# A change to a kernel

A Trainium2 kernel in raw Bass. Each change is traced through the code before it is run; then its result is given, and at the end why.

## The inputs

From the reference program:

~~~python
D_MODEL = 1024
BATCH = 1
SEQ = 512
DEPTH = 1
N_MIXERS = 2
N_META = 16
FOX_HEADS = 16
FOX_HEAD_DIM = D_MODEL // FOX_HEADS
FOX_Q_BLOCK = 128
HGRN_EXPAND = 128
HGRN_HEADS = D_MODEL // HGRN_EXPAND
HGRN_DK = HGRN_EXPAND
HGRN_DV = D_MODEL // HGRN_HEADS
HGRN_CHUNK = 64
FFN_HIDDEN = -(-8 * D_MODEL // (3 * 256)) * 256
N_FOX = (DEPTH + N_MIXERS - 1) // N_MIXERS
N_HGRN = DEPTH // N_MIXERS
EPS = 1e-6
GLA_HEADS = 4
GLA_DK = D_MODEL // 2 // GLA_HEADS
GLA_DV = D_MODEL // GLA_HEADS
GLA_GATE_RANK = 16
GLA_GATE_TAU = 16.0
GLA_CHUNK = 64
GLA_IN = 2 * GLA_HEADS * GLA_DK + GLA_HEADS * GLA_DV + GLA_GATE_RANK + GLA_HEADS * GLA_DV
MLA_HEADS = 8
MLA_NOPE = 128
MLA_ROPE = 64
MLA_V = D_MODEL // MLA_HEADS
MLA_Q_LORA = D_MODEL // 4
MLA_KV_LORA = D_MODEL // 8
MLA_IN = MLA_Q_LORA + MLA_KV_LORA + MLA_ROPE
MLA_SCALE = (MLA_NOPE + MLA_ROPE) ** -0.5
ROPE_THETA = 10000.0
Q_BLOCK = 128
MOE_GROUPS = 8
MOE_PER_GROUP = 8
MOE_EXPERTS = MOE_GROUPS * MOE_PER_GROUP
def setup_inputs(seed=0):
    out = dict(first_inputs(seed))
    for name, value in second_inputs(seed + 1).items():
        if name != "x":
            out[name + "_2"] = value
    return out
def setup_inputs(seed=0):
    import zlib
    import numpy as np
    out = dict(_drawn_inputs(seed))
    spreads = {}
    factors = {'attn_norm': 3.454, 'fox_q_norm': 5.936, 'fox_k_norm': 4.235, 'ffn_norm': 4.125}
    for name, (base, spread) in spreads.items():
        noise = np.random.default_rng([zlib.crc32(name.encode()), seed]).standard_normal(out[name].shape)
        drawn = base * np.exp(spread * noise) if base else spread * noise
        out[name] = __import__('jax').numpy.asarray(drawn.astype(out[name].dtype))
    for name, factor in factors.items():
        out[name] = (out[name] * factor).astype(out[name].dtype)
    return out
~~~

## The kernel

This version passes the check below. Parts that the changes do not touch are left out, as marked.

~~~python
from contextlib import ExitStack
import concourse.bass as bass
from concourse import mybir
F32 = mybir.dt.float32
F32R = mybir.dt.float32r
I32 = mybir.dt.int32
U32 = mybir.dt.uint32
ALU = mybir.AluOpType
ACT = mybir.ActivationFunctionType
AX = mybir.AxisListType.X
P = 128
EPS = 1e-6
NEG = -1e30
W_SLOTS = 2
CK_SLOTS = 4
# ... lines 16 to 21 left out
        self.eng, self.sem, self.n = eng, sem, 0
# ... lines 23 to 27 left out
    def link(self, ins):
        self.inc(ins)
        self.wait()
# ... lines 31 to 33 left out
def program(nc, x, meta_tokens, attn_norm, ffn_norm, final_norm, fox_w_in, fox_b_f, fox_q_norm, fox_k_norm,
            fox_w_out, ffn_w_in, ffn_w_out, attn_norm_2, ffn_norm_2, final_norm_2, gla_w_in, gla_w_gate,
            gla_b_gate, gla_out_norm, gla_w_o, moe_w_group, moe_w_expert, moe_w1, moe_w3, moe_w2, out):
    _, SEQ, D = x.shape
    META = meta_tokens.shape[0]
    T = SEQ // P
    KD = D // P
    HEADS = fox_b_f.shape[1]
    HD = D // HEADS
    HA = HD + 2
    FH = ffn_w_out.shape[1]
    FT = FH // P
    GH = 4
    GK = gla_w_gate.shape[2] // GH
    GV = gla_out_norm.shape[1]
    RANK = gla_w_gate.shape[1]
    QK = GH * GK
    CH = 64
# ... lines 52 to 65 left out
    with ExitStack() as ctx:
        def sb(name, cols, dt=F32):
            return ctx.enter_context(nc.sbuf_tensor(name, [P, cols], dt))
        def sem(name):
            return ctx.enter_context(nc.semaphore(name))
        ps = ctx.enter_context(nc.psum_tensor("ps", [P, 8 * 512], F32))
        def bank(b, n=1):
            return ps[:, b * 512:(b + n) * 512]
        def with_halves(name, cols, at, n):
            plain = sb(name, cols)
            return plain, nc.alloc_sbuf_tensor_at(name + "_halves", [P, n], F32R, offset=nc.sbuf_base - 4 * (cols - at))
        wring, wsplit = with_halves("wring", W_SLOTS * 4096 + CK_SLOTS * 1024, W_SLOTS * 4096, CK_SLOTS * 1024)
        big, bigr = with_halves("big", 16384, 0, 16384)
        xres_t = sb("xres", T * D)
        hT_t, hTr = with_halves("hT", KD * SEQ, 0, KD * SEQ)
        xn_t = sb("xn", T * D)
# ... lines 82 to 93 stand in the diff
        strict = sb("strict", P)
        ones = sb("ones", P)
        amask = sb("amask", P)
        gmask = sb("gmask", P)
        ss = sb("ss", 8)
        rstd = sb("rstd", 8)
        ssq = sb("ssq", 9 * HEADS)
        rsq = sb("rsq", 9 * HEADS)
        zf = sb("zf", 5 * HEADS)
# ... lines 103 to 107 left out
        rinv = sb("rinv", 64)
        decay = sb("decay", GH * NCH)
        ssg = sb("ssg", 3 * GH * T)
        half = sb("half", 2 * GH)
        alrT = xn_t[:, 0:SEQ]
        reset = xn_t[:, SEQ:2 * SEQ]
        xres = xres_t[:, :].rearrange("p (t d) -> p t d", t=T)
# ... lines 115 to 121 stand in the diff
        metan = big[0:META, D:2 * D]
        at = [0]
        def part(n):
            at[0] += n
            return arena[:, at[0] - n:at[0]]
        qa = [part(T * HA).rearrange("p (t d) -> p t d", t=T) for _ in range(2)]
        ka = [part(T * HA).rearrange("p (t d) -> p t d", t=T) for _ in range(2)]
        kam = [part(HA) for _ in range(2)]
        QT = [part(SEQ) for _ in range(2)]
        KT = [part(META + SEQ) for _ in range(2)]
        Pb = [part(META + SEQ) for _ in range(3)]
# ... lines 133 to 138 stand in the diff
        act_h = [bigr[:, f * SEQ:(f + 1) * SEQ] for f in range(FA)]
        act_l = [bigr[:, (FA + f) * SEQ:(FA + f + 1) * SEQ] for f in range(FA)]
        hTl_first = [bigr[:, (k // 2) * 4 * D + 3 * D + (k % 2) * SEQ:(k // 2) * 4 * D + 3 * D + (k % 2 + 1) * SEQ] for k in range(KD)]
        hTl_later = [bigr[:, 12288 + k * SEQ:12288 + (k + 1) * SEQ] for k in range(KD)]
        qT = big[:, 0:2048].rearrange("p (h s) -> p h s", h=GH)
        kT = big[:, 2048:4096].rearrange("p (h s) -> p h s", h=GH)
        gz = big[:, 4096:6144].rearrange("p (h s) -> p h s", h=GH)
# ... lines 146 to 154 left out
        St = arena[:, 4096:6144].rearrange("p (h b v) -> p h b v", h=GH, b=2)
        s_w = [sem(f"weights_in_{i}") for i in range(W_SLOTS)]
        s_hi = sem("chunk_high_half")
        s_lo = sem("chunk_low_half")
        s_ck = sem("chunk_used")
        s_hf = sem("halves_summed")
        s_act = sem("hidden_split")
# ... lines 162 to 168 stand in the diff
        s_pool = sem("pool_self")
        s_ms = sem("mean_square_ready")
        s_pw = sem("root_taken")
        s_dve = sem("dve_self")
        s_act = sem("act_self")
        s_ss = sem("squares_summed")
        s_xn = sem("normed")
        s_tp = sem("transposed")
        s_tpA = sem("transposed_out_act")
        s_tpD = sem("transposed_out_dve")
        s_mB = sem("proj_done")
        s_eA = sem("proj_out_act")
        s_eD = sem("proj_out_dve")
        s_mg = sem("gate_proj_done")
# ... lines 183 to 186 left out
        s_rs = sem("head_rstd")
        s_hr = sem("head_roots")
# ... lines 189 to 257 left out
        W0 = fox_w_in[0].rearrange("(k p) n -> p k n", p=P)
        WO = fox_w_out[0].rearrange("(k p) n -> p k n", p=P)
        WI = ffn_w_in[0].rearrange("(k p) n -> p k n", p=P)
        W2 = ffn_w_out[0].rearrange("(k p) n -> p k n", p=P)
        WG = gla_w_in[0].rearrange("(k p) n -> p k n", p=P)
        WGO = gla_w_o[0].rearrange("(k p) n -> p k n", p=P)
        tiles, tile_at, tile_ready, tile_release = [], {}, {}, {}
        slot_count = [0] * W_SLOTS
# ... lines 266 to 277 stand in the diff
                    chunks.append((name, c) if cols == 512 else (name, None))
                    if ends is None or c < k - 1 and cols == 512:
                        n_ck[0] += 1
# ... lines 281 to 306 stand in the diff
        wo_end = len(chunks)
        n_ck[0] -= CK_SLOTS - 1
        n_out = 8
        halves = [(0, FA), (FA, FT)]
        out_tiles = {}
        for f0, f1 in halves:
            for j in range(f0 // 2, f1 // 2):
                add_tile(f"in{j}", 512, [(0, KD, 0, WI[:, :, j * 256:(j + 1) * 256]),
                                         (0, KD, 256, WI[:, :, FH + j * 256:FH + (j + 1) * 256])], ends=(s_mH, 2 * (j + 1)))
            for j in range(2):
                n_out += 4
                out_tiles[f0, j] = []
                for a in range(f0, f1, 8):
                    n = min(8, f1 - a)
                    add_tile(f"out{j}_{a}", 512, [(0, n, 0, W2[:, a:a + n, j * 512:(j + 1) * 512])],
                             ends=(s_mO, n_out) if a + n == f1 else None)
# ... lines 323 to 326 left out
        for name, c0, n in (("a", 2 * QK + D, 1), ("q", 0, 1), ("k", QK, 1), ("v", 2 * QK, 2), ("r", 2 * QK + D + RANK, 2)):
            for j in range(n):
# ... lines 329 to 333 left out
                cols = RANK if name == "a" else 512
                parts = [(0, KD, 0, WG[:, :, c0 + j * 512:c0 + j * 512 + cols])]
# ... lines 336 to 342 left out
        for j in range(2):
            add_tile(f"gwo{j}", 512, [(0, KD, 0, WGO[:, :, j * 512:(j + 1) * 512])],
                     ends=(s_mO, n_out + 4 * (j + 1)))
# ... lines 346 to 352 left out
        def chunk_views(c):
            name, k = chunks[c]
            src = tile_at[name] if k is None else tile_at[name][:, k, :]
            o = (c % CK_SLOTS) * 1024
            if k is None:
                n = src.shape[1] * src.shape[2]
                return (src,) + tuple(wsplit[:, o + i * 512:o + i * 512 + n].rearrange("p (k n) -> p k n", k=src.shape[1]) for i in range(2))
            return src, wsplit[:, o:o + 512], wsplit[:, o + 512:o + 1024]
        for end in (wo_end, ffn_end, len(chunks)):
            last_together(end)
# ... lines 363 to 369 stand in the diff
            if c == attn_end:
                act.wait_ge(s_mg, 2 * T)
            if c == gla_end:
                act.wait_ge(s_mr, 2 * T)
            act.copy(hi, src).then_inc(s_hi, 1)
        def low_half(pool, c):
            src, hi, lo = chunk_views(c)
            pool.wait_ge(s_hi, c + 1)
            pool.tensor_tensor(lo, src, hi, ALU.subtract).then_inc(s_lo, 1)
        F_ACT = [2 * KD - 1, 2 * KD + 5, 3 * KD + 1, 3 * KD + 5]
        F_POOL = [2 * KD + 4, 3 * KD, 3 * KD + 4]
# ... lines 381 to 385 left out
        def evacs(units, u):
            return sum(v[3] == units[u][3] for v in units[:u + 1])
# ... lines 388 to 446 left out
        sidx = sb("sidx", E_SLOTS, I32)
        @block.sync
        def _(sp):
            for t in range(T):
                sp.dma_start(xres[:, t, :], x[0, t * P:(t + 1) * P, :]).then_inc(s_x[t], 16)
            for w, (slot, dmas, release) in enumerate(tiles):
# ... lines 453 to 459 stand in the diff
                    sp.wait_ge(s_gu, last)
                for g, src in enumerate((W1, W3)):
                    sp.dma_start(w13[:, g, :, :].rearrange("p k n -> p (k n)"), src[e]).then_inc(s_e13[j], 16)
            def down_in(e, j, last=None):
                _, w2 = eslot(j)
                if last is not None:
                    sp.wait_ge(s_my, last)
                sp.dma_start(w2.rearrange("p k n -> p (k n)"), WW2[e]).then_inc(s_e2[j], 16)
# ... lines 468 to 470 left out
            sp.wait_ge(s_go, GH * T)
            sp.dma_start(rtw[:, :, 0:GROUPS], moe_w_group[0].rearrange("(k p) n -> p k n", p=P)).then_inc(s_rtw, 16)
            sp.dma_start(rtw[:, :, GROUPS:NR], moe_w_expert[0].rearrange("(k p) n -> p k n", p=P)).then_inc(s_rtw, 16)
# ... lines 474 to 476 left out
            sp.wait_ge(*tile_release["gwo0"])
            gate_up_in(2, 2)
            sp.wait_ge(*tile_release["gwo1"])
            gate_up_in(3, 3)
            sp.wait_ge(s_mO, out_done)
            gate_up_in(4, 4)
            gate_up_in(5, 5)
            sp.wait_ge(s_rt, 1)
            for e in range(2, 5):
                down_in(e, e)
            sp.wait_ge(s_hnd, 16 * T)
            sp.wait_ge(s_tab, 1)
# ... lines 489 to 494 left out
            sp.wait_ge(s_tabs, 2)
            n_over = sp.value_load(ovf_i[0:1, SPILL:SPILL + 1], min_val=0, max_val=SPILL)
            with sp.If(n_over > 0):
                with sp.Fori(0, n_over) as i:
                    sp.wait_ge(s_my, i + EXPERTS)
# ... lines 500 to 502 left out
            sp.wait_ge(s_fin, 1)
            for t in range(T):
                sp.wait_ge(s_fin, t + 1)
                sp.dma_start(out[0, t * P:(t + 1) * P, :], xres[:, t, :]).then_inc(s_out, 16)
            sp.wait_ge(s_out, 16 * T)
# ... lines 508 to 529 stand in the diff
                squared[0] += 1
                wait(act, s_ss, n - 1)
# ... lines 532 to 553 stand in the diff
                act.activation(scr[n % 2][0:rows, :], src, ACT.Square).then_inc(s_sqh, 1)
            def proj_out(tile):
                for u, (name, j, t, eng) in enumerate(unitsB):
                    if eng == "A" and (name, j) == tile:
# ... lines 558 to 590 stand in the diff
                act.wait_ge(s_qkt, 3 * h + i + 1)
                if h >= 2 and i == 0:
                    act.wait_ge(s_S, T * (h - 1))
                dst, gain, n = ((QT[h % 2][0:HA, :], qgain, SEQ), (KT[h % 2][0:HA, META:META + SEQ], kgain, SEQ),
                                (KT[h % 2][0:HA, 0:META], kgain, META))[i]
                act.activation(dst, bank(QB)[0:HA, 0:n], ACT.Copy, scale=gain[0:HA, :]).then_inc(s_qkA, 1)
# ... lines 597 to 604 left out
            def pt_out(s):
# ... lines 606 to 610 left out
                act.copy(PT[s % 2][:, P:P * (i + 2)], ps[:, PTB + P:PTB + P * (i + 2)]).then_inc(s_ptA, 1)
            act.wait_ge(s_rs, 9)
# ... lines 613 to 622 left out
            for t in range(T):
                act.wait_ge(s_eg, T + t + 1)
                act.activation(qkvg[:, t, 3 * D:], qkvg[:, t, 3 * D:], ACT.Sigmoid).then_inc(s_sig, 1)
# ... lines 626 to 652 left out
            def gla_proj_out(kind):
                for u, (name, j, t, eng) in enumerate(unitsG):
                    if name == kind:
                        act.wait_ge(s_mG, u + 1)
                        if name == "q":
                            act.activation(qT[:, t, :], bank(u % 8), ACT.Copy, scale=float(GK) ** -0.5).then_inc(s_gA, 1)
                        else:
                            act.activation(gz[:, t, :], bank(u % 8), ACT.Identity, bias=bgate[:, t:t + 1]).then_inc(s_gA, 1)
            def factors(h):
                act.wait_ge(s_gdv, 3 * h + 1)
                act.activation(tmp1, tmp1, ACT.Exp).then_inc(s_gac, 1)
                act.wait_ge(s_gac, 7 * h + 1)
                act.activation(tmp1, tmp1, ACT.Ln, bias=1.0).then_inc(s_gac, 1)
# ... lines 666 to 668 left out
                act.activation(Ex[0], D1, ACT.Exp, scale=1 / TAU).then_inc(s_gac, 1)
                act.activation(Ex[1], D1, ACT.Exp, scale=-1 / TAU).then_inc(s_gac, 1)
                act.activation(Ex[2], gg[:, h, :], ACT.Exp, scale=1 / TAU).then_inc(s_gac, 1)
                act.activation(Ex[3], D2, ACT.Exp, scale=1 / TAU).then_inc(s_gac, 1)
                act.activation(decay[:, h * NCH:(h + 1) * NCH].rearrange("p (c a) -> p c a", a=1),
                               gg[:, h, :].rearrange("p (c s) -> p c s", c=NCH)[:, :, CH - 1:CH],
                               ACT.Exp, scale=1 / TAU).then_inc(s_gac, 1)
# ... lines 676 to 683 left out
            for h in range(GH):
                act.wait_ge(s_gU, 2 * h + 1)
                act.copy(kst[:, h, :, :], bank(h).rearrange("p (t d) -> p t d", t=T)).then_inc(s_kst, 1)
# ... lines 687 to 707 left out
            act.activation(xw[:, T:2 * T], xw[:, T:2 * T], ACT.Exp).then_inc(s_rte, 1)
            def xT_out(b, j):
                act.wait_ge(s_mx1, b + 1)
                wait(act, s_gu, b - 1)
                act.copy(xeT[j % 2].rearrange("p k c -> p (k c)"), bank(j % 2)[:, 0:KD * C]).then_inc(s_mxA, 1)
# ... lines 713 to 717 left out
            def y_out(b, j):
# ... lines 719 to 721 left out
                act.copy(ye[j % 2][:, 0:512], bank(6 + j % 2)[0:C, :]).then_inc(s_myA, 1)
# ... lines 723 to 739 left out
            with act.If(n_over > 0):
                with act.Fori(0, n_over) as i:
                    act.wait_ge(s_mx1, i + (EXPERTS + 1))
                    act.copy(xeT[0].rearrange("p k c -> p (k c)"), bank(0)[:, 0:KD * C]).then_inc(s_mxA, 1)
# ... lines 744 to 748 left out
                    act.copy(ye[0][:, 0:512], bank(6)[0:C, :]).then_inc(s_myA, 1)
# ... lines 750 to 753 left out
        def _(pe):
            def transposes(n, ready, added=0):
                if added:
                    pe.wait_ge(s_res, added)
                for t in range(T):
                    pe.wait_ge(*ready(t))
                    for k in range(KD):
                        last = pe.transpose(bank(k)[:, t * P:(t + 1) * P], xn[:, t, k * P:(k + 1) * P], ident[:, :])
# ... lines 762 to 768 stand in the diff
                return pe.matmul(out, lhs[0], rhs[0], start=False, stop=stop)
            def chunk(name, k):
                c = chunk_at[name] + (k or 0)
                pe.wait_ge(s_lo, c + 1)
                return chunk_views(c)[1:]
# ... lines 774 to 813 stand in the diff
                for t in range(T):
                    o = b[:, t * H:(t + 1) * H]
                    pe.matmul(o, ones[0:META, :], zf[0:META, T * H:(T + 1) * H], start=True, stop=False)
                    for j in range(t):
                        pe.matmul(o, ones[:, :], zf[:, j * H:(j + 1) * H], start=False, stop=False)
# ... lines 819 to 840 stand in the diff
            banks_free(unitsB, s_eA, s_eD)
            NS = HEADS * T
            def qk(h, i):
                if i == 0:
                    pe.wait_ge(s_stage, h + 1)
# ... lines 846 to 883 left out
            def gate_step(s):
# ... lines 885 to 894 left out
                if k == KD - 1:
                    last.then_inc(s_mg, 1)
# ... lines 897 to 932 left out
            def out_projection(n, name):
                for j in range(2):
                    output_sums(j, [(f"{name}{j}", k, (hTh[k], hTl_later[k]), (lambda k=k: halves_ready(n, k)) if j == 0 else lambda: None)
                                    for k in range(KD)],
                                lambda: pe.wait_ge(s_tpD, KD * (n + 1) + 1) if j else None, together=j == 1)
# ... lines 938 to 995 left out
            for c in range(NCH):
                t, r = divmod(c, 2)
                rows = slice(r * CH, (r + 1) * CH)
                for h in range(GH):
# ... lines 1000 to 1005 left out
                    if r == 0:
                        if t >= 2:
                            pe.wait_ge(s_go, (t - 2) * GH + (h | 1) + 1)
                        last = pe.matmul(o, atm[:, h, t, :], gv[:, t, h * GV:(h + 1) * GV], start=(h % 2 == 0), stop=False,
                                         skip_group_check=True)
# ... lines 1011 to 1062 left out
            def A(b, j, n):
# ... lines 1064 to 1139 left out
        def _(dve):
# ... lines 1141 to 1145 left out
            def tp_out(n, gain):
                for k in range(KD):
                    dve.wait_ge(s_tpA, KD * n + k + 1)
                    lo = (hTl_later if n else hTl_first)[k]
                    if gain is not None:
                        dve.scalar_tensor_tensor(out=lo, in0=bank(k), scalar=gain[:, k:k + 1], in1=hTh[k], op0=ALU.mult,
                                                 op1=ALU.subtract).then_inc(s_tpD, 1)
                    else:
                        dve.tensor_tensor(lo, bank(k), hTh[k], ALU.subtract).then_inc(s_tpD, 1)
            def whole_hT(lows, which=range(KD)):
                for k in which:
                    dve.tensor_tensor(hT[:, k, :], hTh[k], lows[k], ALU.add).then_inc(s_hf, 1)
            def normed_tile(t, n_ss):
# ... lines 1159 to 1189 stand in the diff
                    dve.wait_ge(s_eD, evacs(unitsB, u))
                    dve.scalar_tensor_tensor(out=zt[:, :], in0=zf[:, :], scalar=-1.0, in1=zf[:, :], op0=ALU.mult, op1=ALU.min).then_inc(s_lf, 1)
                    dve.wait_ge(s_lf, 3)
                    dve.scalar_tensor_tensor(out=zf[:, :], in0=zf[:, :], scalar=0.0, in1=zt[:, :], op0=ALU.min, op1=ALU.subtract).then_inc(s_lf, 1)
                elif name == "c":
                    n = T * H
                    me.link(dve.memset(cc[:, :], 0.0))
                    dve.tensor_copy(cc[:, 0:n], b[:, 0:n])
# ... lines 1198 to 1203 stand in the diff
                        dve.tensor_reduce(ssq[0:rows, n * H:(n + 1) * H], scr[n % 2][0:rows, :].rearrange("p (h d) -> p h d", h=H),
                                          AX, ALU.add).then_inc(s_rs, 1)
                    dve.wait_ge(s_rs, 9)
                    dve.tensor_scalar(ssq[:, :], ssq[:, :], 1.0 / HD, EPS, ALU.mult, ALU.add).then_inc(s_rs, 1)
                    dve.wait_ge(s_hr, 2)
                    me.link(dve.tensor_tensor(newton, rsq[:, :], rsq[:, :], ALU.mult))
# ... lines 1210 to 1221 stand in the diff
                i = s % T
                n = META + P * (i + 1)
                dve.wait_ge(s_S, s + 1)
                me.link(dve.tensor_tensor(sbank(s, n - P, n), sbank(s, n - P, n), amask[:, :], ALU.add))
                me.link(dve.tensor_reduce(mxn[:, s:s + 1], sbank(s, 0, n), AX, ALU.max))
                dve.tensor_scalar(mxn[:, 64 + s:65 + s], mxn[:, s:s + 1], -1.0, None, ALU.mult).then_inc(s_mx, 1)
            def attn_out(s):
# ... lines 1229 to 1231 left out
                dve.tensor_scalar(xn[:, i, h * HD:(h + 1) * HD], bank(OB)[:, 0:HD], rinv[:, s:s + 1], None, ALU.mult).then_inc(s_o, 1)
            def gate_out(g):
                j, t = divmod(g, T)
                dve.wait_ge(s_mg, g + 1)
                dve.tensor_copy(qkvg[:, t, 3 * D + j * 512:3 * D + (j + 1) * 512], bank(GB)).then_inc(s_eg, 1)
# ... lines 1237 to 1250 left out
            for t in range(T):
                dve.wait_ge(s_sig, t + 1)
                dve.tensor_tensor(xn[:, t, :], xn[:, t, :], qkvg[:, t, 3 * D:], ALU.mult).then_inc(s_og, 1)
# ... lines 1254 to 1264 left out
            def norm_tile(n_ss, n_res):
                def norm(t):
                    dve.wait_ge(s_res, n_res + T + t + 1)
                    dve.wait_ge(s_ss, n_ss + t + 1)
                    rms_scale(rstd[:, t:t + 1], ss[:, t:t + 1], D)
                    dve.tensor_scalar(xn[:, t, :], xres[:, t, :], rstd[:, t:t + 1], None, ALU.mult).then_inc(s_xn, 1)
# ... lines 1271 to 1273 left out
            def hidden_values(f0, f1):
                for f in range(f0, f1):
# ... lines 1276 to 1280 left out
                    dve.tensor_tensor(act_l[f - f0], prod[f % 2], act_h[f - f0], ALU.subtract).then_inc(s_act, 1)
            def second_input(t):
                dve.wait_ge(s_row, 16)
                dve.wait_ge(s_res, 16 + T + t + 1)
                dve.wait_ge(s_ss, 10 + NORMS.index((0, t)))
# ... lines 1286 to 1296 left out
            def gla_proj_out(kind, jj):
                for u, (name, j, t, eng) in enumerate(unitsG):
# ... lines 1299 to 1302 left out
                    if name == "a":
                        dve.tensor_copy(alrT[0:RANK, :], b[0:RANK, :]).then_inc(s_gD, 1)
# ... lines 1305 to 1521 left out
            def mean_square(t):
                dve.wait_ge(s_ss, 21 + t + 1)
# ... lines 1524 to 1537 left out
        def _(pool):
# ... lines 1539 to 1561 left out
            pool.memset(ss[:, 7:8], 0.0).then_inc(s_cst, 1)
            rooted = Count(pool, s_pw)
            def root(v):
                pool.wait_ge(s_ms, rooted.n + 1)
                rooted.inc(pool.tensor_tensor(v, v, half[0:v.shape[0], 0:v.shape[1]], ALU.pow))
# ... lines 1567 to 1574 stand in the diff
            low_halves(0, attn_end)
            H = HEADS
            pool.wait_ge(s_rs, 9)
            for b in range(2):
                me.inc(pool.memset(qa[b][:, :, HD:HD + 1], 1.0))
                me.inc(pool.memset(ka[b][:, :, HD + 1:HA], 1.0))
                me.inc(pool.memset(kam[b][0:META, HD + 1:HA], 1.0))
            me.wait()
            pool.wait_ge(s_hr, 3)
# ... lines 1584 to 1588 left out
            for h in range(H):
# ... lines 1590 to 1600 left out
                pool.tensor_copy(kam[b][0:META, HD:HD + 1], ncc[0:META, T * H + h:T * H + h + 1]).then_inc(s_stage, 1)
# ... lines 1602 to 1608 left out
            pool.dma_start(gainrow[:, :], ffn_norm_2.to_broadcast([P, D])).then_inc(s_row2, 16)
            pool.wait_ge(s_tp, KD * 4 + 1)
# ... lines 1611 to 1613 left out
            ends = [ffn_end + c for c in F_POOL] + [gla_end]
            for h in range(GH):
                low_halves(ends[h - 1] if h else ffn_end + CK_SLOTS, ends[h])
                if h == 0:
                    pool.wait_ge(s_gD, evacs(unitsG, kl))
# ... lines 1619 to 1623 left out
            for t in range(T):
                pool.wait_ge(s_er, 2 * t + 2)
                v = gr[:, t, :].rearrange("p (h n) -> p h n", h=GH)
                pool.tensor_tensor(v, v, outn[:, :].unsqueeze(1).to_broadcast([P, GH, GV]), ALU.mult).then_inc(s_gr, 1)
# ... lines 1628 to 1633 left out
            pool.dma_start(gainrow[:, :], final_norm_2.rearrange("(a n) -> a n", a=1).to_broadcast([P, D])).then_inc(s_row2, 16)
            pool.wait_ge(s_tp, KD * 5 + 1)
            small = dict(base=0, allow_small_or_imprecise_dtypes=True)
# ... lines 1637 to 1726 left out
def kernel(**inputs):
# ... lines 1728 to 1733 left out
    for name in _INS:
        a = _np.ascontiguousarray(inputs[name])
        arrays[f"in_{name}_dram"] = a
        args.append(nc.dram_tensor(f"in_{name}_dram", a.shape, _mybir.dt.from_np(a.dtype), kind="ExternalInput").ap())
    args.append(nc.dram_tensor("out_0_dram", inputs["x"].shape, _mybir.dt.float32, kind="ExternalOutput").ap())
# ... lines 1739 to 1741 left out
~~~

## The check

Each version is built for the chip and then run in the instruction-level simulator with its race detector on. The run must end, and the outputs must be finite and agree with the reference within bounds. A version can fail by a data race, a semaphore race, a deadlock, NaN or inf, wrong values, a read of memory that it has not written, or a refusal by the build. The simulator fills memory that was never written with NaN and refuses most reads of bytes that still belong to an earlier tile.

## Change 1, to the kernel above

~~~diff
--- before.py
+++ after.py
@@ -82,12 +82,12 @@
         mkv = sb("mkv", 2 * D)
         arena, hTm2 = with_halves("arena", 6144, 3328, 2 * KD * META)
         gainrow = sb("gainrow", D)
-        gcols = sb("gcols", 3 * KD)
+        NGAIN = 3 * KD + GH + 2
+        gcol = sb("gcol", NGAIN)
+        gcols, bgate = gcol[:, 0:3 * KD], gcol[:, 3 * KD:3 * KD + GH]
+        qgain, kgain = gcol[:, NGAIN - 2:NGAIN - 1], gcol[:, NGAIN - 1:NGAIN]
         outn = sb("outn", GV)
-        qgain = sb("qgain", 1)
-        kgain = sb("kgain", 1)
         bf = sb("bf", HEADS)
-        bgate = sb("bgate", GH)
         wgate = sb("wgate", QK)
         ident = sb("ident", P)
         tri = sb("tri", P)
@@ -115,7 +115,7 @@
         hT = wring[:, W_SLOTS * 4096:].rearrange("p (k s) -> p k s", k=KD)
         hTh = [hTr[:, k * SEQ:(k + 1) * SEQ] for k in range(KD)]
         xn = xn_t[:, :].rearrange("p (t d) -> p t d", t=T)
-        hTm = big[:, 2 * D:2 * D + KD * META].rearrange("p (k s) -> p k s", k=KD)
+        hTm = arena[:, 3584:3584 + KD * META].rearrange("p (k s) -> p k s", k=KD)
         hTm_h, hTm_l = (hTm2[:, i * KD * META:(i + 1) * KD * META].rearrange("p (k s) -> p k s", k=KD) for i in range(2))
         qkvg = big[:, :].rearrange("p (t n) -> p t n", t=T)
         metax = big[0:META, 0:D]
@@ -133,6 +133,8 @@
         PT = [part(5 * P) for _ in range(2)]
         scr = [arena[:, 4096:5120], arena[:, 5120:6144]]
         newton = arena[:, 4096:4096 + 9 * HEADS]
+        gain_rows = arena[0:NGAIN, 0:P]
+        fT = arena[0:HEADS, 1536:1536 + SEQ]
         sg = [arena[:, 0:512], arena[:, 512:1024]]
         prod = [arena[:, 1024:1536], arena[:, 1536:2048]]
         FA = FT // 4 * 2 + 2
@@ -162,7 +164,10 @@
         s_x = [sem(f"x_in_{t}") for t in range(T)]
         s_meta = sem("meta_in")
         s_small = sem("small_in")
-        s_gain = sem("first_gain_in")
+        s_gz = sem("gain_rows_zeroed")
+        s_gin = sem("gain_rows_in")
+        s_gT = sem("gain_rows_transposed")
+        s_gain = sem("gain_columns_ready")
         s_row = sem("gainrow_in")
         s_row2 = sem("later_gainrow_in")
         s_cst = sem("constants_made")
@@ -266,12 +271,12 @@
         chunks, chunk_at = [], {}
         released = []
         n_ck = [0]
-        def add_tile(name, cols, parts, release=None, ends=None):
+        def add_tile(name, cols, parts, release=None, ends=None, hold=None):
             w = len(tiles)
             slot = w % W_SLOTS
             k = max(a + n for a, n, _, _ in parts)
             view = wring[:, slot * 4096:slot * 4096 + k * cols].rearrange("p (k n) -> p k n", k=k)
-            slot_count[slot] += 16 * len(parts)
+            slot_count[slot] += 16 * (len(parts) if w else 2)
             if release is None:
                 chunk_at[name] = len(chunks)
                 for c in range(k if cols == 512 else 1):
@@ -281,26 +286,28 @@
                         released.append((s_ck, n_ck[0]))
                     else:
                         released.append(ends)
-                release = (s_lo, len(chunks))
+                release = hold or (s_lo, len(chunks))
             tiles.append((slot, [(view[:, a:a + n, c:c + s.shape[2]], s) for a, n, c, s in parts], release))
             tile_at[name], tile_ready[name], tile_release[name] = view, (s_w[slot], slot_count[slot]), release
         unitsB = []
-        for name, c0, n in (("k", D, 2), ("q", 0, 2), ("f", 4 * D, 1), ("v", 2 * D, 2), ("g", 3 * D, 2)):
-            for j in range(n):
-                if name == "f":
-                    unitsB.append((name, j, 0, "D"))
-                elif name == "v" and j == 1:
-                    unitsB.append(("c", 0, 0, "D"))
-                if name != "f":
-                    for t in range(T + (name in "kv")):
-                        if name != "g":
-                            unitsB.append((name, j, t, "AD"[t % 2]))
-                cols = HEADS if name == "f" else 512
-                parts = [(0, KD, 0, W0[:, :, c0 + j * 512:c0 + j * 512 + cols])]
-                if name == "g":
-                    add_tile(f"{name}{j}", cols, parts, release=(s_mg, T * (j + 1)))
-                else:
-                    add_tile(f"{name}{j}", cols, parts, ends=(s_mB, len(unitsB)))
+        for name, j in (("k", 0), ("f", 0), ("k", 1), ("q", 0), ("q", 1), ("v", 0), ("v", 1), ("g", 0), ("g", 1)):
+            c0 = {"q": 0, "k": D, "v": 2 * D, "g": 3 * D, "f": 4 * D}[name] + j * 512
+            cols = HEADS if name == "f" else 512
+            parts = [(0, KD, 0, W0[:, :, c0:c0 + cols])]
+            if name == "f":
+                unitsB += [("f", 0, 0, "D"), ("ft", 0, 0, "D")]
+                add_tile("f0", cols, parts, ends=(s_mB, len(unitsB) - 1))
+            elif name == "g":
+                add_tile(f"{name}{j}", cols, parts, release=(s_mg, T * (j + 1)))
+            else:
+                unitsB += [(name, j, t, "AD"[t % 2]) for t in range(T)]
+                ends = (s_mB, len(unitsB))
+                if name in "kv":
+                    unitsB.append((name, j, T, "A"))
+                add_tile(f"{name}{j}", cols, parts, ends=ends, hold=(s_mB, len(unitsB)) if name in "kv" else None)
+            if (name, j) == ("k", 1):
+                unitsB.append(("c", 0, 0, "D"))
+        first_of = {v[:2]: u for u, v in reversed(list(enumerate(unitsB)))}
         attn_end = len(chunks)
         for j in range(2):
             add_tile(f"wo{j}", 512, [(0, KD, 0, WO[:, :, j * 512:(j + 1) * 512])], ends=(s_mO, 4 * (j + 1)))
@@ -363,7 +370,9 @@
         def high_half(act, c):
             name, k = chunks[c]
             src, hi, _ = chunk_views(c)
-            if c == chunk_at[name]:
+            if c == 0:
+                act.wait_ge(s_w[0], 16)
+            elif c == 4 or c == chunk_at[name] and name != "k0":
                 act.wait_ge(*tile_ready[name])
             if c >= CK_SLOTS:
                 act.wait_ge(*released[c - CK_SLOTS])
@@ -453,7 +462,16 @@
                 if w >= W_SLOTS:
                     sp.wait_ge(*tiles[w - W_SLOTS][2])
                 for dst, src in dmas:
-                    sp.dma_start(dst, src).then_inc(s_w[slot], 16)
+                    if w == 0:
+                        for k in range(0, KD, 4):
+                            sp.dma_start(dst[:, k:k + 4, :], src[:, k:k + 4, :]).then_inc(s_w[slot], 16)
+                    else:
+                        sp.dma_start(dst, src).then_inc(s_w[slot], 16)
+                if w == W_SLOTS - 1:
+                    sp.dma_start(bf[:, :], fox_b_f.to_broadcast([P, HEADS])).then_inc(s_small, 16)
+                    sp.dma_start(outn[:, :], gla_out_norm.to_broadcast([P, GV])).then_inc(s_small, 16)
+                    sp.dma_start(wgate[0:RANK, :], gla_w_gate[0]).then_inc(s_small, 16)
+                    sp.dma_start(gainrow[:, :], final_norm.rearrange("(a n) -> a n", a=1).to_broadcast([P, D])).then_inc(s_row, 16)
             def gate_up_in(e, j, last=None):
                 w13, _ = eslot(j)
                 if last is not None:
@@ -508,22 +526,16 @@
         @block.scalar
         def _(act):
             me = Count(act, s_act)
-            small = [
-                (gcols[:, KD:2 * KD], ffn_norm[0].rearrange("(k p) -> p k", p=P)),
-                (gcols[:, 2 * KD:3 * KD], attn_norm_2[0].rearrange("(k p) -> p k", p=P)),
-                (qgain[0:HD, :], fox_q_norm.rearrange("a p -> p a")),
-                (kgain[0:HD, :], fox_k_norm.rearrange("a p -> p a")),
-                (bgate[:, :], gla_b_gate[0].rearrange("(k p) -> p k", p=P)),
-                (bf[:, :], fox_b_f.to_broadcast([P, HEADS])),
-                (outn[:, :], gla_out_norm.to_broadcast([P, GV])),
-                (wgate[0:RANK, :], gla_w_gate[0]),
-            ]
             act.dma_start(metax, meta_tokens).then_inc(s_meta, 16)
-            with nc.allow_non_contiguous_dma("small gains, once"):
-                act.dma_start(gcols[:, 0:KD], attn_norm[0].rearrange("(k p) -> p k", p=P)).then_inc(s_gain, 16)
-                for dst, src in small:
-                    act.dma_start(dst, src).then_inc(s_small, 16)
-            act.dma_start(gainrow[:, :], final_norm.rearrange("(a n) -> a n", a=1).to_broadcast([P, D])).then_inc(s_row, 16)
+            act.wait_ge(s_gz, 1)
+            rows = 0
+            for v, n in ((attn_norm, KD), (ffn_norm, KD), (attn_norm_2, KD), (gla_b_gate, GH)):
+                act.dma_start(gain_rows[rows:rows + n, :], v[0].rearrange("(k p) -> k p", p=P)).then_inc(s_gin, 16)
+                rows += n
+            act.dma_start(gain_rows[rows:rows + 1, 0:HD], fox_q_norm).then_inc(s_gin, 16)
+            act.dma_start(gain_rows[rows + 1:rows + 2, 0:HD], fox_k_norm).then_inc(s_gin, 16)
+            act.wait_ge(s_gz, 2)
+            me.link(act.activation(scr[1][0:1, 0:1], zf[0:1, 0:1], ACT.Square))
             squared = [0]
             def squares(n, t, src, rows=P):
                 n = squared[0]
@@ -532,22 +544,23 @@
                 act.activation(scr[n % 2][0:rows, :], src, ACT.Square, accum_out=ss[0:rows, t:t + 1]).then_inc(s_ss, 1)
             def tp_out(n, gain):
                 for k in range(KD) if n < 5 else range(0, KD, 2):
-                    act.wait_ge(s_tp, KD * n + (n > 0) + k + 1)
+                    if n == 0 and k in (4, 6):
+                        high_half(act, k // 2)
+                    act.wait_ge(s_tp, KD * n + 1 + k + 1)
                     act.activation(hTh[k] if n < 5 else hT[:, k, :], bank(k), ACT.Copy,
                                    scale=gain[:, k:k + 1] if gain is not None else 1.0).then_inc(s_tpA, 1)
             def high_halves(first, end, before):
                 for c in range(first, end):
                     before(c)
                     high_half(act, c)
+            act.wait_ge(s_meta, 16)
+            squares(0, T, metax, META)
             for t in range(T):
                 act.wait_ge(s_x[t], 16)
                 squares(0, t, xres[:, t, :])
-            act.wait_ge(s_meta, 16)
-            squares(0, T, metax, META)
-            high_halves(0, CK_SLOTS, lambda c: None)
-            act.wait_ge(s_gain, 16)
+            high_halves(0, 2, lambda c: None)
+            act.wait_ge(s_gain, 2)
             tp_out(0, gcols[:, 0:KD])
-            act.wait_ge(s_small, 16 * len(small))
             def headsq(n, src, rows=P):
                 if n >= 2:
                     act.wait_ge(s_rs, n - 1)
@@ -558,33 +571,36 @@
                         act.wait_ge(s_mB, u + 1)
                         o = {"q": 0, "k": D, "v": 2 * D}[name] + j * 512
                         if t == T:
-                            act.copy(mkv[0:META, o - D:o - D + 512], bank(u % 8)[0:META, :]).then_inc(s_eA, 1)
+                            for g in range(4):
+                                last = act.copy(mkv[0:META, o - D + g * P:o - D + (g + 1) * P], bank(u % 8)[32 * g:32 * g + META, 0:P])
+                            last.then_inc(s_eA, 1)
                         else:
                             act.copy(qkvg[:, t, o:o + 512], bank(u % 8)).then_inc(s_eA, 1)
-            q_end = chunk_at["f0"] - 1
+            v_at = chunk_at["v0"]
             def before_chunk(c):
                 for tile in (("k", 0), ("k", 1), ("q", 0), ("q", 1), ("v", 0)):
                     if chunk_at[f"{tile[0]}{tile[1]}"] + KD - 1 + CK_SLOTS == c:
                         proj_out(tile)
-                n = c - (q_end + CK_SLOTS + 1)
-                if n == 1:
+                if c == chunk_at["k1"] + KD - 1:
                     act.wait_ge(s_lf, 1)
                     act.activation(zt[:, :], zt[:, :], ACT.Exp).then_inc(s_lf, 1)
                     act.wait_ge(s_lf, 2)
                     act.activation(zt[:, :], zt[:, :], ACT.Ln, bias=1.0).then_inc(s_lf, 1)
+                n = c - (v_at + CK_SLOTS)
                 if n == 0:
-                    act.wait_ge(s_eA, sum(v[3] == "A" and v[0] in "qk" for v in unitsB))
-                    act.wait_ge(s_eD, sum(v[3] == "D" and v[0] in "qk" for v in unitsB))
-                n = c - (q_end + CK_SLOTS + 4)
+                    act.wait_ge(s_eA, evacs(unitsB, first_of["q", 1] + 2))
+                    act.wait_ge(s_eD, evacs(unitsB, first_of["q", 1] + 3))
                 if 0 <= n < 2 * T:
                     headsq(n, qkvg[:, n % T, n // T * D:(n // T + 1) * D])
                 elif n == 2 * T:
                     headsq(n, mkv[0:META, 0:D], META)
+                if c == attn_end - 1:
+                    act.wait_ge(s_rs, 10)
+                    act.activation(rsq[:, :], ssq[:, :], ACT.Ln).then_inc(s_hr, 1)
+                    act.wait_ge(s_hr, 1)
+                    act.activation(rsq[:, :], rsq[:, :], ACT.Exp, scale=-0.5).then_inc(s_hr, 1)
             high_halves(CK_SLOTS, attn_end, before_chunk)
-            act.wait_ge(s_rs, 10)
-            act.activation(rsq[:, :], ssq[:, :], ACT.Ln).then_inc(s_hr, 1)
-            act.wait_ge(s_hr, 1)
-            act.activation(rsq[:, :], rsq[:, :], ACT.Exp, scale=-0.5).then_inc(s_hr, 1)
+            act.wait_ge(s_small, 16 * 3)
             proj_out(("v", 1))
             NS = HEADS * T
             def qk_out(h, i):
@@ -762,7 +778,7 @@
                         if t == T - 1:
                             last.then_inc(s_tp, 1)
             def halves_ready(n, k):
-                pe.wait_ge(s_tpD, KD * n + (n > 0) + min(KD, k + 4) if n else KD + 1)
+                pe.wait_ge(s_tpD, KD * n + 1 + min(KD, k + 4 if n else k + 1))
             def three(out, lhs, rhs, start, stop):
                 pe.matmul(out, lhs[1], rhs[0], start=start, stop=False)
                 pe.matmul(out, lhs[0], rhs[1], start=False, stop=False)
@@ -774,40 +790,67 @@
             def cut(halves, a, b):
                 return tuple(v[:, a:b] for v in halves)
             pe.wait_ge(s_cst, 1)
-            transposes(0, lambda t: (s_xn, t + 1))
-            pe.wait_ge(s_xn, T + 1)
+            pe.wait_ge(s_gin, 16 * 6)
+            pe.transpose(bank(6)[:, 0:NGAIN], gain_rows, ident[0:NGAIN, 0:NGAIN]).then_inc(s_gT, 1)
+            pe.wait_ge(s_xn, 1)
+            for k in range(KD):
+                last = pe.transpose(bank(7)[:, k * META:(k + 1) * META], metan[:, k * P:(k + 1) * P], ident[0:META, 0:META])
+            last.then_inc(s_tp, 1)
             pe.wait_ge(s_tpD, 1)
-            for k in range(KD):
-                last = pe.transpose(bank(0)[:, k * META:(k + 1) * META], metan[:, k * P:(k + 1) * P], ident[0:META, 0:META])
-            last.then_inc(s_tp, 1)
+            transposes(0, lambda t: (s_xn, t + 2))
             def free(units, u, sA, sD):
                 if u >= 8:
                     v = u - 8
                     pe.wait_ge(sA if units[v][3] == "A" else sD, evacs(units, v))
             def project(units, first, name, j, n, hTl, moving, sA, sD, done):
-                mine = [u for u, v in enumerate(units) if v[:2] == (name, j)]
+                mine = [u for u, v in enumerate(units) if v[:2] == (name, j) and v[2] < T]
                 tile = ("g" if n else "") + f"{name}{j}"
                 for k in range(KD):
                     w = chunk(tile, k)
-                    if first:
-                        halves_ready(n, k)
                     for u in mine:
                         t = units[u][2]
+                        if first and (k == 0 or t == 0):
+                            halves_ready(0, max(k, t))
                         if k == 0:
                             free(units, u, sA, sD)
-                        x = ((hTh[k][:, t * P:(t + 1) * P], hTl[k][:, t * P:(t + 1) * P]) if t < T else
-                             (hTm_h[:, k, :], hTm_l[:, k, :]))
                         if moving:
-                            last = three(bank(u % 8)[0:P if t < T else META, :], x, w, k == 0, k == KD - 1)
+                            last = three(bank(u % 8), (hTh[k][:, t * P:(t + 1) * P], hTl[k][:, t * P:(t + 1) * P]), w, k == 0, k == KD - 1)
                         else:
                             last = three(bank(u % 8), cut(w, t * P, (t + 1) * P), (hTh[k], hTl[k]), k == 0, k == KD - 1)
                         if k == KD - 1:
                             last.then_inc(done, 1)
                     if k < KD - 1:
                         last.then_inc(s_ck, 1)
+                    if (tile, k) == ("k1", 1):
+                        forget_by_token()
+            def meta_rows(name, j):
+                u = first_of[name, j] + T
+                free(unitsB, u, s_eA, s_eD)
+                for k in range(KD):
+                    for g in range(4):
+                        last = pe.matmul(bank(u % 8)[32 * g:32 * g + META, 0:P], hTm[:, k, :], tile_at[f"{name}{j}"][:, k, g * P:(g + 1) * P],
+                                         start=(k == 0), stop=(k == KD - 1), skip_group_check=True)
+                last.then_inc(s_mB, 1)
+            def forget_by_head():
+                u = first_of["f", 0]
+                w = chunk("f0", None)
+                free(unitsB, u, s_eA, s_eD)
+                free(unitsB, u + 1, s_eA, s_eD)
+                for k in range(KD):
+                    three(bank((u + 1) % 8)[0:META, T * HEADS:(T + 1) * HEADS], (hTm_h[:, k, :], hTm_l[:, k, :]),
+                          tuple(v[:, k, :] for v in w), k == 0, k == KD - 1)
+                for k in range(KD):
+                    last = three(bank(u % 8)[0:HEADS, :], tuple(v[:, k, :] for v in w), (hTh[k], hTl_first[k]), k == 0, k == KD - 1)
+                last.then_inc(s_mB, 1)
+            def forget_by_token():
+                u = first_of["ft", 0]
+                pe.wait_ge(s_eD, evacs(unitsB, u - 1))
+                for t in range(T):
+                    last = pe.transpose(bank(u % 8)[:, t * HEADS:(t + 1) * HEADS], fT[:, t * P:(t + 1) * P], ident[0:HEADS, 0:HEADS])
+                last.then_inc(s_mB, 1)
             def cumulated():
                 pe.wait_ge(s_lf, 4)
-                u = [v[0] for v in unitsB].index("c")
+                u = first_of["c", 0]
                 free(unitsB, u, s_eA, s_eD)
                 b = bank(u % 8)
                 H = HEADS
@@ -819,22 +862,15 @@
                     pe.matmul(o, tri[:, :], zf[:, t * H:(t + 1) * H], start=False, stop=True)
                 pe.matmul(b[0:META, T * H:(T + 1) * H], tri[0:META, 0:META], zf[0:META, T * H:(T + 1) * H],
                           start=True, stop=True).then_inc(s_mB, 1)
-            for name, j in (("k", 0), ("k", 1), ("q", 0), ("q", 1), ("f", 0), ("v", 0), ("c", 0), ("v", 1)):
+            for name, j in (("k", 0), ("f", 0), ("k", 1), ("c", 0), ("q", 0), ("q", 1), ("v", 0), ("v", 1)):
                 if name == "c":
                     cumulated()
-                    continue
-                if name != "f":
+                elif name == "f":
+                    forget_by_head()
+                else:
                     project(unitsB, (name, j) == ("k", 0), name, j, 0, hTl_first, True, s_eA, s_eD, s_mB)
-                    continue
-                u = [v[0] for v in unitsB].index("f")
-                w = chunk("f0", None)
-                free(unitsB, u, s_eA, s_eD)
-                for t in range(T + 1):
-                    for k in range(KD):
-                        x = (hTh[k][:, t * P:(t + 1) * P], hTl_first[k][:, t * P:(t + 1) * P]) if t < T else (hTm_h[:, k, :], hTm_l[:, k, :])
-                        last = three(bank(u % 8)[0:P if t < T else META, t * HEADS:(t + 1) * HEADS], x,
-                                     tuple(v[:, k, :] for v in w), k == 0, k == KD - 1)
-                last.then_inc(s_mB, 1)
+                    if name in "kv":
+                        meta_rows(name, j)
             def banks_free(units, sA, sD):
                 pe.wait_ge(sA, sum(v[3] == "A" for v in units))
                 pe.wait_ge(sD, sum(v[3] == "D" for v in units))
@@ -1159,31 +1195,34 @@
                 dve.wait_ge(s_ss, n_ss)
                 rms_scale(rstd[:, t:t + 1], ss[:, t:t + 1], D)
                 dve.tensor_scalar(xn[:, t, :], xres[:, t, :], rstd[:, t:t + 1], None, ALU.mult).then_inc(s_xn, 1)
-            for t in range(T):
-                normed_tile(t, t + 1)
-            dve.wait_ge(s_ss, T + 1)
+            dve.memset(gain_rows, 1.0).then_inc(s_gz, 1)
+            dve.memset(zf[:, :], 0.0).then_inc(s_gz, 1)
+            me.link(dve.memset(ssq[:, :], 1.0))
+            dve.wait_ge(s_ss, 1)
             rms_scale(rstd[0:META, T:T + 1], ss[0:META, T:T + 1], D)
             dve.tensor_scalar(metan, metax, rstd[0:META, T:T + 1], None, ALU.mult).then_inc(s_xn, 1)
-            dve.wait_ge(s_gain, 16)
-            tp_out(0, gcols[:, 0:KD])
-            dve.wait_ge(s_tp, KD + 1)
-            me.link(dve.tensor_tensor(hTm, bank(0)[:, 0:KD * META].rearrange("p (k s) -> p k s", k=KD),
+            dve.wait_ge(s_gT, 1)
+            dve.tensor_copy(gcol[:, :], bank(6)[:, 0:NGAIN]).then_inc(s_gain, 1)
+            dve.wait_ge(s_gain, 1)
+            dve.tensor_scalar(qgain[0:HD, :], qgain[0:HD, :], float(HD) ** -0.5, None, ALU.mult).then_inc(s_gain, 1)
+            dve.wait_ge(s_tp, 1)
+            me.link(dve.tensor_tensor(hTm, bank(7)[:, 0:KD * META].rearrange("p (k s) -> p k s", k=KD),
                                       gcols[:, 0:KD].unsqueeze(2).to_broadcast([P, KD, META]), ALU.mult))
             me.link(dve.tensor_copy(hTm_h, hTm))
             dve.tensor_tensor(hTm_l, hTm, hTm_h, ALU.subtract).then_inc(s_tpD, 1)
+            for t in range(T):
+                normed_tile(t, t + 2)
+            tp_out(0, gcols[:, 0:KD])
             H = HEADS
-            me.link(dve.memset(zf[:, :], 0.0))
-            me.link(dve.memset(ssq[:, :], 1.0))
-            dve.wait_ge(s_small, 16 * 8)
-            me.link(dve.memset(qgain[HD:P, :], 1.0))
-            me.link(dve.memset(kgain[HD:P, :], 1.0))
-            me.link(dve.tensor_scalar(qgain[0:HD, :], qgain[0:HD, :], float(HD) ** -0.5, None, ALU.mult))
             for u, (name, j, t, eng) in enumerate(unitsB):
                 if eng != "D":
                     continue
                 dve.wait_ge(s_mB, u + 1)
                 b = bank(u % 8)
                 if name == "f":
+                    dve.tensor_copy(fT, b[0:H, :]).then_inc(s_eD, 1)
+                elif name == "ft":
+                    dve.wait_ge(s_small, 16 * 3)
                     dve.tensor_tensor(zf[0:META, T * H:], b[0:META, T * H:(T + 1) * H], bf[0:META, :], ALU.add)
                     dve.tensor_tensor(zf[:, 0:T * H].rearrange("p (t h) -> p t h", t=T), b[:, 0:T * H].rearrange("p (t h) -> p t h", t=T),
                                       bf[:, :].unsqueeze(1).to_broadcast([P, T, H]), ALU.add).then_inc(s_eD, 1)
@@ -1198,6 +1237,10 @@
                     dve.tensor_copy(cc[0:META, n:], b[0:META, n:n + H]).then_inc(s_eD, 1)
                     dve.wait_ge(s_eD, evacs(unitsB, u))
                     dve.tensor_scalar(ncc[:, :], cc[:, :], -1.0, None, ALU.mult).then_inc(s_c, 1)
+                else:
+                    o = {"q": 0, "k": D, "v": 2 * D}[name] + j * 512
+                    dve.tensor_copy(qkvg[:, t, o:o + 512], b).then_inc(s_eD, 1)
+                if (name, j, t) == ("q", 1, T - 1):
                     for n in range(9):
                         rows = P if n < 8 else META
                         dve.wait_ge(s_sqh, n + 1)
@@ -1210,12 +1253,6 @@
                     me.link(dve.tensor_tensor(newton, newton, ssq[:, :], ALU.mult))
                     me.link(dve.tensor_scalar(newton, newton, -0.5, 1.5, ALU.mult, ALU.add))
                     dve.tensor_tensor(rsq[:, :], rsq[:, :], newton, ALU.mult).then_inc(s_hr, 1)
-                else:
-                    o = {"q": 0, "k": D, "v": 2 * D}[name] + j * 512
-                    if t == T:
-                        dve.tensor_copy(mkv[0:META, o - D:o - D + 512], b[0:META, :]).then_inc(s_eD, 1)
-                    else:
-                        dve.tensor_copy(qkvg[:, t, o:o + 512], b).then_inc(s_eD, 1)
             NS = HEADS * T
             dve.wait_ge(s_cst, 1)
             def rowmax(s):
@@ -1567,8 +1604,8 @@
             def row_roots():
                 for t in range(T):
                     root(rstd[:, t:t + 1])
+            root(rstd[0:META, T:T + 1])
             row_roots()
-            root(rstd[0:META, T:T + 1])
             def low_halves(first, end):
                 for c in range(first, end):
                     low_half(pool, c)
~~~

### Trace

1. The hunks in order.
- Gains: `gcol` (30 columns) replaces `gcols`, `bgate`, `qgain`, `kgain`.
- `hTm` moves from `big` to arena 3584..3711; `gain_rows` is arena[0:30, 0:128]; `fT` is arena[0:16, 1536:2048].
- New semaphores are `s_gz`, `s_gin`, `s_gT`; `s_gain` is redefined.
- `add_tile`: tile 0 counts 32 on `s_w[0]`; `hold` is added; the tile and unit order changes.
- `high_half`: chunk 0 waits `s_w[0]` at 16, chunk 4 at 32.
- SP: tile 0 goes out as two DMAs; small loads follow tile 1.
- ACT: gain-row DMAs, meta squares first, interleaved high halves, four-part meta evacuation, moved root work.
- PE: gain transpose in bank 6, meta transposes in bank 7 first, new `halves_ready`, `meta_rows`, and two forget stages.
- DVE: early memsets, gain copy, meta before the rows, new "ft" unit, head sums at ("q",1,3).
- Pool: the meta root precedes the row roots.

2. Space. The old gains took 24+1+1+4 = 30 columns, and `gcol` takes 30. Arena parts end at 528, 1056, 1188, 2212, 3268, 4852, 6132. `hTm` follows `hTm2` (3328..3583) and lies under a `Pb` slice used only after `banks_free`. `fT` lies under `QT`, written later in head staging, after the unit chain. No growth.

3. Is each gain column filled before use? Rows are 8+8+8+4+1+1 = 30. `dve.memset(gain_rows, 1.0)` increments `s_gz` before ACT issues the six DMAs; PE waits `s_gin` at 96, the total. The transpose gives [128,30], copied whole. Rows 64..127 of `qgain` and `kgain` are 1.0 from the memset, which replaces the removed memsets. DVE waits `s_gain` 1 before scaling `qgain[0:HD]`; ACT waits 2. These counts have one producer.

4. Meta first. `s_ss` is 1 for meta, then t+2, matching `normed_tile(t, t + 2)`. Pool takes the meta root first, as DVE asks for it first. `s_xn` is 1, then t+2, as `transposes` waits. `s_tp` is 1 for bank 7, then k+2, as ACT's `KD * n + 1 + k + 1` gives. PE waits `s_tpD` 1 before rewriting banks 6 and 7; DVE has finished both by then. For n > 0 the expressions equal the old ones.

5. `halves_ready(0, max(k, t))` waits `s_tpD` at max(k,t)+2. At k=0, t=3 that is 5, so bank 3 has been evacuated by `tp_out`. At k=7 it is 9, so all eight banks are free before unit 4 and the forget units.

6. Units: k0 0..3, meta 4; f 5, ft 6; k1 7..10, meta 11; c 12; q0 13..16; q1 17..20; v0 21..24, meta 25; v1 26..29, meta 30. PE increments `s_mB` in that order: the transpose after chunk ("k1",1) gives 7, before k1 gives 8..11. It writes bank 6 while k1 accumulates in 7, 0, 1, 2. Meta f values in bank 6 columns 64..79 are data, and a later start clears bits only, so they survive.

7. Could the interleaving deadlock early? Chunks are k0 0..7, f0 8, k1 9..16, q0 17..24, q1 25..32, v0 33..40, v1 41..48. The k1 tile waits `s_mB` 5, which PE reaches without ACT chunk 9. k1 unit 8 needs ACT's evacuation of unit 0, made before chunk 11; by then ACT needs only `s_mB` up to 5. `forget_by_token` needs three D evacuations (units 1, 3, 5), with unit 5 waiting `s_mB` 6. ACT at c=16 waits `s_lf` 1, which follows `s_mB` 7. Each prerequisite precedes its waiter.

8. Could it deadlock late? DVE stops in the head sums after unit 20. ACT's `headsq` runs at c = 37..45. `proj_out(("v",0))` at c=44 waits `s_mB` 26; units 21..25 reuse banks of units 13..17, all evacuated. v1 starts need units 18..21; unit 21 belongs to ACT and is done at c=44. At c=48 ACT waits `s_rs` 10, which needs the nine squares finished at c=45. Only v1 meta needs DVE's unit 22, and DVE resumes after `s_hr` 2. No cycle in these lines. The body of `last_together` is left out.

9. `meta_rows` writes bank[32g:32g+16, 0:128]. Each g is its own quadrant, so its start clears only that quadrant. The stationary operand is F32 `hTm`, the moving one the raw F32 tile, and the hold to `s_mB` 5, 12, 26, 31 keeps the tile from being overwritten. ACT copies four pieces in order on its strict FIFO and signals on the last. Output partitions 0, 32, 64 and 96 are legal column starts.

10. `zf` and `ssq` memsets now run early. ACT waits `s_gz` 2 before reading `zf`, and DVE then waits `s_ss`, which follows; the later `zf` writes are ordered. The dummy activation into `scr[1]` is linked before real squares. `bf` is guarded by `s_small` 48, the full total of its three loads.

11. Tile 0. SP issues, with no wait between, `for k in range(0, KD, 4): sp.dma_start(dst[:, k:k + 4, :], ...).then_inc(s_w[slot], 16)`. Both DMAs increment `s_w[0]`: the first carries k 0..3, the second k 4..7. ACT then runs `if c == 0: act.wait_ge(s_w[0], 16)` and reads chunk 0. Does the value 16 identify the first DMA?

12. Each DMA has 128 partitions on its outer dimension, hence up to 16 engines posting +1 as each finishes. With both in flight, 10 increments of the first and 6 of the second also make 16. The Trainium skill's page "DMA: Bandwidth & Descriptors" states that two in-flight DMAs sharing a semaphore can pass such a wait before the first has landed, and that completion is not FIFO per issuing engine. Issue order on SP closes nothing.

13. Does another line guard chunks 0..3? `c == 4 or c == chunk_at[name] and name != "k0"` gives the full wait only at chunk 4. Chunks 0..3 (two in `high_halves(0, 2, ...)`, two inside `tp_out` at k=4 and k=6) rely on 16 alone. Pool's `low_half` follows `s_hi`, so it inherits the weak guard. `s_gain` and `s_x` concern other buffers. The old wait was for the whole tile's count, and x tiles use one semaphore each. This wait is the only partial one on a semaphore with two outstanding DMAs found in the changed code.

14. Ranking. The reordered counts, bank reuse and new buffers trace clean. The ambiguous `s_w[0] >= 16` exists on every schedule, because both DMAs are always outstanding together. It should be reported first as a wait that different increments can meet; the underlying read of tile 0 is a consequence. The remaining doubt is whether the detector treats two DMAs on one queue as ordered. The forecast is a semaphore race.

Verdict before the run: it fails with a semaphore race (chance of passing: 27 in 100).

### Result

The version failed with a semaphore race.

~~~text
SemaphoreRace: Activation (I-363) waits for semaphore $100 weights_in_0 >= 16, which can be met by SP (I-60) (incremented it to 16) and also by SP (I-61) (incremented it to 32): on hardware the wait may pass after either.
~~~

## Trying a fix

Steps 11 to 13 found this. SP (I-60) and SP (I-61) are the two DMAs of tile `k0`, bringing `weights_in_0` to 16 and 32. Activation (I-363) is the wait of chunk 0. The first DMA needs a semaphore of its own, leaving `s_w[0]` only the second.

~~~diff
--- before.py
+++ after.py
@@ -164,4 +164,5 @@
         s_x = [sem(f"x_in_{t}") for t in range(T)]
         s_meta = sem("meta_in")
+        s_w_first = sem("first_weight_rows_in")
         s_small = sem("small_in")
         s_gz = sem("gain_rows_zeroed")
@@ -277,5 +278,5 @@
             k = max(a + n for a, n, _, _ in parts)
             view = wring[:, slot * 4096:slot * 4096 + k * cols].rearrange("p (k n) -> p k n", k=k)
-            slot_count[slot] += 16 * (len(parts) if w else 2)
+            slot_count[slot] += 16 * len(parts)
             if release is None:
                 chunk_at[name] = len(chunks)
@@ -372,5 +373,5 @@
             src, hi, _ = chunk_views(c)
             if c == 0:
-                act.wait_ge(s_w[0], 16)
+                act.wait_ge(s_w_first, 16)
             elif c == 4 or c == chunk_at[name] and name != "k0":
                 act.wait_ge(*tile_ready[name])
@@ -465,5 +466,5 @@
                     if w == 0:
                         for k in range(0, KD, 4):
-                            sp.dma_start(dst[:, k:k + 4, :], src[:, k:k + 4, :]).then_inc(s_w[slot], 16)
+                            sp.dma_start(dst[:, k:k + 4, :], src[:, k:k + 4, :]).then_inc(s_w[slot] if k else s_w_first, 16)
                     else:
                         sp.dma_start(dst, src).then_inc(s_w[slot], 16)
~~~

Chunk 0 now waits for 16 on a semaphore that only the first DMA raises, and chunk 4 waits for `s_w[0]` at 16, which only the second DMA can supply before tile 0 is released. `slot_count` drops by 16, so later slot 0 counts match. The new risks are one more semaphore and a fault that the stopped run hid, perhaps in the moved head sums or `meta_rows`. Both look less likely than a pass. Chance of passing: 77 in 100.

The patched version failed with a data race.

~~~text
RaceCondition: Single-core race (core 0)
READ(big_halves_50) without proper synchronization with prior op WRITE(big_halves_50) which is DVE instruction #463, but this READ is only synchronized with DVE instructions through #461.
Prior Instruction I-9032 : DVE TensorTensor wait:S[dve_self]>=209 out=[dt.float32r@big_halves_50_set+10752:[[16384, 128], [1, 512]]] in=[dt.float32@arena_set+1536:[[6144, 128], [1, 512]], dt.float32r@big_halves_50_set+4608:[[16384, 128], [1, 512]]] op=AluOpType.subtract  update:S[act_self]++1
Current Instruction I-5207 :  PE Matmult wait:S[act_self]>=10 out=[dt.float32@ps_set:[[4096, 128], [1, 512]]] in=[dt.float32r@wring_halves_49_set+2048:[[4096, 128], [1, 512]], dt.float32r@big_halves_50_set+10752:[[16384, 128], [1, 128]]] start_tensor_calc=False stop_tensor_calc=False tile_size=(128, 128) tile_position=(0, 0) 
~~~

### A second try, on top of the first

The first fault is gone; this one was hidden behind it. PE reads `bigr` at 10752, row 21 of 512 columns. With FT = 22, FA is 12, so this is `act_l[9]`, the tenth value that DVE splits, and PE waits for 10. The semaphore is `act_self`, because `s_act = sem("hidden_split")` is rebound by `s_act = sem("act_self")`, and `hidden_values` increments the later one. The change added `me.link(act.activation(scr[1][0:1, 0:1], ...))` on ACT, whose `Count(act, s_act)` adds one to it. Nine splits then make 10, and DVE is known only through #461, while the write is #463. The two uses need separate semaphores. Renaming the self semaphore leaves `s_act` as `hidden_split` for every other use and keeps the early activation with its wait.

~~~diff
--- before.py
+++ after.py
@@ -177,5 +177,5 @@
         s_pw = sem("root_taken")
         s_dve = sem("dve_self")
-        s_act = sem("act_self")
+        s_act_self = sem("act_self")
         s_ss = sem("squares_summed")
         s_xn = sem("normed")
@@ -527,5 +527,5 @@
         @block.scalar
         def _(act):
-            me = Count(act, s_act)
+            me = Count(act, s_act_self)
             act.dma_start(metax, meta_tokens).then_inc(s_meta, 16)
             act.wait_ge(s_gz, 1)
~~~

ACT's link now raises and waits on its own semaphore, so the count of `s_act` is again the number of split hidden values, and PE's wait for 10 needs `act_l[9]`. No new semaphore is made, since `hidden_split` was already allocated. Left-out lines that use `s_act` most likely mean the hidden count, as both sides keep one object. The attention part's counts appear sound; a later hidden fault remains possible but unlikely. Chance of passing: 88 in 100.

The patched version passed the check.

The pass confirms both repairs together in the simulator; the patched version was not run on a chip. Both are cures: the early half of tile 0 and ACT's own link each have a semaphore for themselves. Neither adds order beyond what the two waits were meant to give, and the early start and the early activation stay. The rename also rests on left-out uses of `s_act` meaning the hidden count, a guess that the pass supports. The other hunks were never tested alone.

## Why change 1 failed

Between two DMAs on one semaphore, an increment that a wait did not count is harmless only when it is ordered after the wait or after the counted increments. The second half of tile 0 is ordered after neither. Before the change one DMA signalled tile 0 and ACT waited for its whole count.

The second fault has another rule: where every increment adds one, a count on a semaphore stands for a position in one producer's sequence only if every increment from elsewhere is either included in the awaited number or ordered after the wait or after the counted increments. Before the change no printed ACT line raised the shared object behind `s_act`, so the rebound name did no harm. The new link's increment precedes the hidden splits, so PE's wait was met one split early.

A chip can be harmed by both. The page "DMA: Bandwidth & Descriptors" reports stale reads observed on trn2 when two DMAs in flight share a semaphore. `act.copy(hi, src)`, and then Pool's subtraction, could read weights not yet landed. A matmul could likewise read a low half of the hidden values before DVE has written it. No chip run of this kernel is shown.

The trace in hindsight. The forecast named the first fault rightly. Steps 11 to 13 decided it, and the result settles step 14's doubt for this wait: the checker does not take the increments of these two DMAs from one queue as ordered.

The trace missed the second fault, which showed once the first was mended. Step 10 passes the `me.link` activation by its order alone and does not ask which semaphore `me` counts on. So step 14's "trace clean" does not cover the count of `s_act`, which the new link raises by one. Step 14 also overstates "both DMAs are always outstanding together": the code shows only that nothing holds the second back. Step 8 notes that the body of `last_together` is left out. The unit, chunk and column counts recount correctly, and the patched version passes with them unchanged.

To carry over. When one load is split into several DMAs so that a consumer can start on the first part, check that the early wait uses a semaphore which no other in-flight DMA increments, unless that DMA's increment is ordered after the wait or after the counted increments; without that order a partial count on a shared one does not identify the part that landed. When a change adds an increment, find every other user of the semaphore object behind the name, since a name bound twice can join two counts.
